# A change to a kernel

A Trainium2 kernel in Tile. Each change is traced through the code before it is run; then its result is given, and at the end why.

## The inputs

From the reference program:

~~~python
D_MODEL = 1024
BATCH = 1
SEQ = 1024
DEPTH = 1
PLE_DIM = 256
ATT_HEADS = 8
ATT_KV_HEADS = 2
HEAD_DIM = 64
ATT_WIDTH = ATT_HEADS * HEAD_DIM
KV_WIDTH = ATT_KV_HEADS * HEAD_DIM
WINDOW = 128
BLOCK_Q = 128
ROPE_THETA = 10000.0
RWKV_HEADS = 8
RWKV_HEAD = 64
RWKV_WIDTH = RWKV_HEADS * RWKV_HEAD
DECAY_LORA = 64
AAA_LORA = 64
GATE_LORA = 128
RWKV_GN_EPS = 64e-5
ATT_COLS = ATT_WIDTH + 2 * KV_WIDTH
SHIFT_COLS = 3 * RWKV_WIDTH + DECAY_LORA + AAA_LORA + GATE_LORA
GATE_COLS = 2 * D_MODEL
IN_WIDTH = ATT_COLS + SHIFT_COLS + GATE_COLS
N_GROUPS = 4
EXPERTS_PER_GROUP = 8
N_EXPERTS = N_GROUPS * EXPERTS_PER_GROUP
TOP_K = 2
D_EXPERT = 512
MOE_BLOCK = 256
NORM_EPS = 1e-6
NEG_INF = -1e30
kernel_name = "hybrid_swa_rwkv7_hiermoe_block"
~~~

The reference program's inputs, by name, type and shape:

~~~text
x: float32 [1, 1024, 1024]
p: float32 [1, 1, 1024, 256]
positions: int32 [1, 1024]
ln_mix: float32 [1, 1024]
w_in: float32 [1, 1024, 4608]
mu_shift: float32 [1, 1792]
w0: float32 [1, 512]
w_decay_up: float32 [1, 64, 512]
a0: float32 [1, 512]
w_aaa_up: float32 [1, 64, 512]
w_gate_up: float32 [1, 128, 512]
k_k: float32 [1, 512]
k_a: float32 [1, 512]
r_k: float32 [1, 512]
ln_x_w: float32 [1, 512]
ln_x_b: float32 [1, 512]
sinks: float32 [1, 8]
w_branch_att: float32 [1, 512, 1024]
w_branch_rwkv: float32 [1, 512, 1024]
w_out: float32 [1, 1024, 1024]
ln_moe: float32 [1, 1024]
w_group: float32 [1, 1024, 4]
b_group: float32 [1, 4]
w_expert: float32 [1, 1024, 32]
b_expert: float32 [1, 32]
w_gate_e: float32 [1, 32, 1024, 512]
w_up_e: float32 [1, 32, 1024, 512]
w_down_e: float32 [1, 32, 512, 1024]
ln_ple: float32 [1, 1024]
w_ple_gate: float32 [1, 1024, 1024]
w_ple_proj: float32 [1, 256, 1024]
ln_final: float32 [1024]
~~~

## The kernel

This version passes the check below. Parts that the changes do not touch are left out, as marked.

~~~python
import math
from contextlib import ExitStack
from itertools import chain
import concourse.bass as bass
import concourse.tile as tile
from concourse import mybir
from concourse._compat import with_exitstack
F32 = mybir.dt.float32
F32R = mybir.dt.float32r
I32 = mybir.dt.int32
U32 = mybir.dt.uint32
AF = mybir.ActivationFunctionType
ALU = mybir.AluOpType
AX = mybir.AxisListType
PSUM = bass.MemoryType.PSUM
DRAM = bass.MemoryType.DRAM
S = 1024
D = 1024
# ... lines 19 to 25 stand in the diff
VEC = {}
_o = 0
for _n, _c in (("ln_mix", 8), ("mu", 14), ("a0", 4), ("k_k", 4), ("k_a", 4), ("r_k", 4),
               ("ln_x_w", 4), ("ln_x_b", 4), ("ln_ple", 8), ("ln_moe", 8)):
    VEC[_n] = slice(_o, _o + _c)
    _o += _c
# ... lines 32 to 34 left out
for _n, _c in (("ident", 128), ("msk", 128), ("offm", 64), ("offt", 64), ("dm", 64), ("ind2", 2), ("i16", 256), ("tri", 128),
               ("bones", 128), ("band", 256), ("invf", 32)):
    CA[_n] = slice(_o, _o + _c)
    _o += _c
NCA = _o
CB = {}
_o = 0
for _n, _c in (("ident", 128), ("stri", 128), ("ones", 128), ("iota", 128), ("tok", 8),
               ("desc4", 4), ("desc8", 8), ("ecap", 10), ("jrow", NOV)):
    CB[_n] = slice(_o, _o + _c)
    _o += _c
NCB = _o
def _splits(c, bits, n):
    out = []
    for _ in range(n):
# ... lines 50 to 52 left out
        out.append(p)
        c -= p
    return out
class Kern:
    def __init__(self, tc, a):
        self.tc, self.nc, self.a = tc, tc.nc, a
    def mm(self, out, l, r, start=True, stop=True, skip=False):
        return self.nc.tensor.matmul(out, l, r, start=start, stop=stop, skip_group_check=skip)
# ... lines 61 to 63 left out
    def ptile(self, tag="w", bufs=None):
        return self.ps.tile([128, 512], F32, name="ps_" + tag, tag="py" if tag == "mm2" else tag, bufs=bufs or self.psb[tag])
    def blk(self, z, name, dt=F32):
        pool, n = self.big[z]
        return pool.tile([128, 4096], dt, name=name, tag="b" + z, bufs=n)
    def split_into(self, hi, lo, raw):
        self.nc.scalar.activation(hi, raw, AF.Copy)
        self.nc.vector.tensor_sub(lo, raw, hi.bitcast(F32))
    def split(self, raw, n, tag, bufs=2, shape=None):
        nc = self.nc
        shp = list(raw.shape)
        wh = self.wp.tile(shp, F32R, name=tag + "h", tag=tag + "h", bufs=bufs)
        wl = self.wp.tile(shp, F32R, name=tag + "l", tag=tag + "l", bufs=bufs)
        nc.scalar.activation(wh, raw, AF.Copy)
        nc.vector.tensor_sub(wl, raw, wh.bitcast(F32))
        return wh, wl
    def stage_a_load(self, xp):
        self.xs = []
        for t in range(8):
            x = xp.tile([128, D], F32, name="x", bufs=8)
            self.nc.sync.dma_start(x, self.a["x"][t * 128:(t + 1) * 128, :])
            self.xs.append(x)
    def stage_a(self, xp, hh, hl, hf):
# ... lines 87 to 91 left out
        sl = slice(hf * 512, hf * 512 + 512)
        for k in range(8):
# ... lines 94 to 97 left out
            nc.scalar.activation(hh[k][:, sl], p, AF.Copy, scale=g)
            nc.vector.scalar_tensor_tensor(hl[k][:, sl], p, g, hh[k][:, sl].bitcast(F32),
                                           op0=ALU.mult, op1=ALU.subtract)
    def gemm_steps(self, p, wh, wl, hh, hl, hf, nk):
        sl = slice(hf * 512, hf * 512 + 512)
        for k in range(nk):
            self.mm(p, wh[:, k, :], hh[k][:, sl], start=(k == 0), stop=False)
            self.mm(p, wh[:, k, :], hl[k][:, sl], start=False, stop=False)
            self.mm(p, wl[:, k, :], hh[k][:, sl], start=False, stop=(k == nk - 1))
            yield
    def chunk_gemm(self, wh, wl, hh, hl, hf, nk=8, tag="mm"):
        p = self.ptile(tag)
        for _ in self.gemm_steps(p, wh, wl, hh, hl, hf, nk):
            pass
        return p
    def w_cols(self, w, c0, n=128, nk=8):
        raw = self.wp.tile([128, 8, 128], F32, name="raw", tag="raw", bufs=2)
        v = raw[:, :nk, :n]
        self.nc.sync.dma_start(v, w.rearrange("(k p) n -> p k n", p=128)[:, :, c0:c0 + n])
        return v
    def w_chunks(self, w, c0, c1, nk=8):
        for c in range(c0 // 128, c1 // 128):
            wh, wl = self.split(self.w_cols(w, c * 128, nk=nk), 128, "w")
            yield c, wh, wl
    def stage_b_rwkv(self, hh, hl):
        nc = self.nc
        for c, wh, wl in self.w_chunks(self.a["w_in"], 768, 2560):
# ... lines 125 to 127 left out
            for hf in range(2):
                p = self.chunk_gemm(wh, wl, hh, hl, hf)
                t1 = self.ep.tile([128, 512], F32, name="t1", tag="ep", bufs=3)
                nc.scalar.activation(t1, p, AF.Copy, scale=om)
# ... lines 132 to 140 left out
    def qkv_out(self, c, hf, p):
        t1 = self.ep.tile([128, 512], F32, name="t1", tag="ep", bufs=3)
        self.nc.scalar.activation(t1, p, AF.Copy)
        self.nc.sync.dma_start(self.qkvd[c, :, hf * 512:hf * 512 + 512], t1)
    def stage_b_qkv(self, hh, hl, c0):
        for c, wh, wl in self.w_chunks(self.a["w_in"], c0 * 128, 768):
            for hf in range(2):
                self.qkv_out(c, hf, self.chunk_gemm(wh, wl, hh, hl, hf))
    def stage_b_gates(self, hh, hl):
# ... lines 150 to 152 left out
        for c in range(20, 36):
            wh, wl = nxt
            if c + 1 < 36:
                nxt = get(c + 1)
            for hf in range(2):
                p = self.ptile("mm")
                yield from self.gemm_steps(p, wh, wl, hh, hl, hf, 8)
                t1 = self.ep.tile([128, 512], F32, name="t1", tag="ep", bufs=3)
                nc.scalar.activation(t1, p, AF.Tanh, scale=0.5)
                nc.vector.tensor_scalar(t1, t1, 0.5, 0.5, op0=ALU.mult, op1=ALU.add)
                nc.sync.dma_start(self.gT[c - 20, :, hf * 512:hf * 512 + 512], t1)
    def fill(self, n):
        for _ in range(n):
            next(self.filler, None)
    def rope_tables(self, pool):
# ... lines 168 to 170 left out
        pi = pool.tile([128, 8], I32, name="pos_i")
# ... lines 172 to 178 left out
        nc.vector.tensor_tensor(r, pf[:, :, None].to_broadcast([128, 8, 32]),
                                invf[:, None, :].to_broadcast([128, 8, 32]), op=ALU.mult)
# ... lines 181 to 197 left out
    def att_block(self, n, ap):
        nc = self.nc
        cs = self.cos_sin
        tok = slice(n * 128, n * 128 + 128)
        cos = cs[:, n, 0, :]
        def rope(p, nh, dst_add):
# ... lines 204 to 206 left out
            nc.vector.tensor_tensor(ra, v, cos[:, None, None, :].to_broadcast([128, nh, 2, 32]), op=ALU.mult)
            for s in range(2):
                nc.vector.tensor_tensor(rb[:, :, s, :], v[:, :, 1 - s, :],
                                        cs[:, n, 1 + s, None, :].to_broadcast([128, nh, 32]), op=ALU.mult)
# ... lines 211 to 223 left out
        def kadd(ra, rb):
            f = lambda t: t.rearrange("p h s f -> p h (s f)")[:, :, None, :].to_broadcast([128, 2, 2, 64])
            nc.vector.tensor_add(kr, f(ra), f(rb))
        rope(pk[:, 0:128], 2, kadd)
        V = ap.tile([128, 128], F32, name="V", bufs=3)
        nc.scalar.activation(V, pk[:, 128:256], AF.Copy)
# ... lines 230 to 233 left out
        nc.scalar.activation(qT.rearrange("p a b -> p (a b)"), pt, AF.Copy)
# ... lines 235 to 245 left out
        for jj in range(2):
            for par in range(2):
                ps = self.ptile("c")
                rows = slice(par * 64, par * 64 + 64)
                pv = ps.rearrange("p (j k) -> p j k", j=2)[:, :, :nk]
                for j2 in range(2):
                    j = jj * 2 + j2
                    for hi, b in enumerate(halves):
                        self.mm(pv[:, j2, hi * 128:(hi + 1) * 128], qT[rows, j, :], self.kvs[n - 1 + b][0][rows, jj, :])
                dst = sm[:, jj * 2:jj * 2 + 2, par, :nk]
                nc.vector.scalar_tensor_tensor(dst, pv, 0.125, band[:, None, :].to_broadcast([128, 2, nk]),
                                               op0=ALU.mult, op1=ALU.add)
                nc.vector.tensor_reduce(mx.rearrange("p (a b) -> p a b", b=2)[:, jj * 2:jj * 2 + 2, par], dst,
                                        op=ALU.max, axis=AX.X)
# ... lines 260 to 271 left out
        py = self.ptile("py")
# ... lines 273 to 275 left out
        for j in range(4):
            pp = self.ptile("w")
            for par in range(2):
                for hi in range(len(halves)):
                    self.tr(pp[:, par * nk + hi * 128:par * nk + hi * 128 + 128],
                            sm[:, j, par, hi * 128:(hi + 1) * 128])
            PT = ap.tile([128, 512], F32, name="PT", bufs=2)
            if j % 2:
                nc.scalar.activation(PT[:, :2 * nk], pp[:, :2 * nk], AF.Copy)
            else:
                nc.vector.tensor_copy(PT[:, :2 * nk], pp[:, :2 * nk])
            g = j // 2
            for par in range(2):
                for hi, b in enumerate(halves):
                    self.mm(py[par * 64:par * 64 + 64, j * 128:(j + 1) * 128],
                            self.kvs[n - 1 + b][1][:, g * 64:(g + 1) * 64],
                            PT[:, par * nk + hi * 128:par * nk + hi * 128 + 128],
                            start=(hi == 0), stop=(hi == len(halves) - 1))
        yT = ap.tile([128, 4, 128], F32, name="yT", bufs=1)
        nc.scalar.activation(yT.rearrange("p a b -> p (a b)"), py, AF.Copy)
        nc.sync.dma_start(self.yaT.rearrange("c p t -> p c t")[:, :, tok], yT)
    def rwkv_front(self, b, rp):
        nc = self.nc
        st = {}
        tok = slice(b * 128, b * 128 + 128)
# ... lines 301 to 310 left out
        bc = lambda n: self.vec[:, VEC[n]][:, :, None].to_broadcast([128, 4, 128])
# ... lines 312 to 318 left out
        nc.scalar.activation(flat(sg), p, AF.Tanh, scale=0.5)
# ... lines 320 to 332 left out
        nc.scalar.activation(ei, pv, AF.Exp, scale=-1.0)
# ... lines 334 to 358 left out
        nc.scalar.activation(flat(na), flat(na), AF.Identity, scale=-0.5, bias=self.mhalf)
# ... lines 360 to 483 left out
    def rwkv_chunk(self, b, c, st, nxt, rp):
# ... lines 485 to 487 left out
            st["py"] = [self.ptile("py") for _ in range(2)]
# ... lines 489 to 504 left out
        nc.scalar.activation(zs, f(pz), AF.Copy)
# ... lines 506 to 509 left out
        nc.scalar.activation(svu[0:64, :, 0, :], f(pu)[0:64], AF.Copy)
        nc.vector.tensor_copy(svu[64:128, :, 1, :], f(pu)[64:128])
        last = b == 7 and c == 1
        if not last:
# ... lines 514 to 524 left out
            for par in range(2):
                h = slice(par * 64, par * 64 + 64)
                nc.vector.tensor_tensor(ns[h, :, par, :], tmp[h], fc[h].to_broadcast([64, 4, 64]), op=ALU.mult)
            nc.gpsimd.tensor_tensor(self.sm, tmp, fc.to_broadcast([128, 4, 64]), op=ALU.mult)
        for j, par, h in heads:
            self.mm(fy[par][out, j, :], ab[h, c, j, 64:128], svu[h, j, par, :], start=False, stop=j == 3, skip=True)
    def rwkv_out(self, b, st, rp):
# ... lines 532 to 537 left out
        for par in range(2):
            nc.vector.tensor_reduce(s2[:, :, par], fy[par], op=ALU.add, axis=AX.X)
        nc.vector.tensor_scalar(st8, st8, -1.0 / 64, None, op0=ALU.mult)
        for par in range(2):
            nc.vector.tensor_tensor(yc[:, :, par, :], fy[par], s2[:, :, par, None].to_broadcast([128, 4, 64]), op=ALU.add)
# ... lines 543 to 546 left out
        nc.vector.tensor_reduce(vr, sq.rearrange("p a q v -> p (a q) v"), op=ALU.add, axis=AX.X)
        nc.vector.tensor_scalar(vr, vr, 1.0 / 64, 64e-5, op0=ALU.mult, op1=ALU.add)
        vr = self.rsqrt(rp, vr, "gn")
        nc.vector.tensor_tensor(ycf, ycf, vr[:, :, None].to_broadcast([128, 8, 64]), op=ALU.mult)
# ... lines 551 to 554 left out
        for j in range(4):
            nc.scalar.activation(yT[:, j, :], p[:, j * 128:(j + 1) * 128], AF.Identity,
                                 scale=self.vec[:, VEC["ln_x_w"]][:, j:j + 1],
# ... lines 558 to 565 left out
        st = sts[b]
# ... lines 567 to 579 left out
        st = sts[0] = self.rwkv_front(0, rp)
# ... lines 581 to 603 left out
    def mixer_consts_late(self):
        nc, a = self.nc, self.a
        nc.sync.dma_start(self.ca, a["ca"])
        nc.sync.dma_start(self.sinks, a["sinks"][None, :].to_broadcast([128, 8]))
# ... lines 608 to 618 left out
    def common(self, ctx):
        nc, tc = self.nc, self.tc
        gp = ctx.enter_context(tc.tile_pool(name="glob", bufs=1))
# ... lines 622 to 628 left out
        dp = ctx.enter_context(tc.tile_pool(name="dram", bufs=1, space=DRAM))
# ... lines 630 to 637 left out
        self.x2d = dp.tile([S, D], F32, name="x2d")
        self.h2d = dp.tile([S, D], F32, name="h2d")
        self.yb = dp.tile([2 * S, D], F32, name="yb")
        self.ovt = dp.tile([NOV * CAP, 4], F32, name="ovt")
        self.ps = ctx.enter_context(tc.tile_pool(name="ps", bufs=1, space=PSUM))
        self.psb = {"mm": 2, "w": 2, "c": 2, "py": 2, "mm2": 2}
    def mixer(self):
# ... lines 645 to 647 left out
        self.wp = self.c_w.enter_context(tc.tile_pool(name="wp", bufs=1, **R))
        self.ep = self.c_w.enter_context(tc.tile_pool(name="ep", bufs=1, **R))
        c_m = ExitStack()
        self.mixer_consts(c_m.enter_context(tc.tile_pool(name="mc", bufs=1, **R)))
        ks = lambda t: [t[k // 4][:, (k % 4) * S:(k % 4 + 1) * S] for k in range(8)]
        hh = ks([self.blk("0", f"hh{i}", F32R) for i in range(2)])
        hl = ks([self.blk("0", f"hl{i}", F32R) for i in range(2)])
        with tc.tile_pool(name="xp", bufs=1) as xp:
            self.stage_a_load(xp)
            w = [(c, *self.split(self.w_cols(self.a["w_in"], c * 128), 128, "w")) for c in range(2)]
            for hf in range(2):
                self.stage_a(xp, hh, hl, hf)
                for c, wh, wl in w:
                    self.qkv_out(c, hf, self.chunk_gemm(wh, wl, hh, hl, hf))
            self.mixer_consts_late()
        with tc.tile_pool(name="qk", bufs=1) as ap:
            self.stage_b_qkv(hh, hl, 2)
# ... lines 665 to 669 left out
            self.stage_b_rwkv(hh, hl)
        with tc.tile_pool(name="rp", bufs=1) as rp:
            sts = {}
            self.filler = chain(self.stage_b_gates(hh, hl), self.lazy(self.branch_a))
# ... lines 674 to 676 left out
            for _ in self.filler:
                pass
        c_m.close()
    @staticmethod
    def lazy(f):
        yield from f()
    def load_y(self, z, src, name):
        hi, lo = self.blk(z, name + "h", F32R), self.blk(z, name + "l", F32R)
        for c in range(4):
            for h in range(2):
                sl = slice(c * S + h * 512, c * S + h * 512 + 512)
                t = self.ep.tile([128, 512], F32, name="ysp", tag="ep", bufs=3)
                self.nc.sync.dma_start(t, src[c, :, h * 512:h * 512 + 512])
                self.split_into(hi[:, sl], lo[:, sl], t)
        return tuple([t[:, c * S:c * S + S] for c in range(4)] for t in (hi, lo))
    def branch(self, name, y, br, emit, tags):
        nc = self.nc
        n = 0
        for c2 in range(4):
            raw = self.wp.tile([128, 4, 256], F32, name="raw", tag="raw", bufs=2)
            nc.sync.dma_start(raw, self.a[name].rearrange("(k p) n -> p k n", p=128)[:, :, c2 * 256:c2 * 256 + 256])
            wh, wl = self.split(raw, 256, "w")
            for i in range(2):
                c = 2 * c2 + i
                cs = slice(i * 128, i * 128 + 128)
                for h in range(2):
# ... lines 703 to 706 left out
                    yield from self.gemm_steps(p, wh[:, :, cs], wl[:, :, cs], *y, h, 4)
                    emit(c, h, g, p)
    def branch_a(self):
# ... lines 710 to 713 left out
        yield from self.branch("w_branch_att", y, 0, emit, ("mm",))
    def branch_b(self):
        y = self.load_y("1", self.yrT, "yb")
        self.mhi = [self.blk("12"[h], f"mhi{h}", F32R) for h in range(2)]
        self.mlo = [self.blk("0", f"mlo{h}", F32R) for h in range(2)]
        nc = self.nc
        def emit(c, h, g, p):
            sl = slice(c * 512, c * 512 + 512)
# ... lines 722 to 726 left out
        for _ in self.branch("w_branch_rwkv", y, 1, emit, ("mm", "c")):
            pass
    def load_wo(self):
        his, los = [], []
        v = self.a["w_out"].rearrange("(k p) n -> p k n", p=128)
        for q, z in enumerate("02"):
            lo, hi = self.blk(z, f"wol{q}", F32R), self.blk(z, f"woh{q}", F32R)
            for k in range(4):
                sl = slice(k * D, k * D + D)
                raw = self.wp.tile([128, D], F32, name="raw", tag="raw", bufs=2)
                self.nc.sync.dma_start(raw, v[:, 4 * q + k, :])
                self.split_into(hi[:, sl], lo[:, sl], raw)
                los.append(lo[:, sl])
                his.append(hi[:, sl])
        return his, los
    def rms_rstd(self, pool, x, tag, junk=None):
        nc = self.nc
        jk = junk if junk is not None else pool.tile([128, D], F32, name="jk", tag="jk", bufs=1)
        m = pool.tile([128, 1], F32, name=tag + "m", tag=tag + "m", bufs=4)
        nc.scalar.activation(jk, x, AF.Square, accum_out=m)
        nc.vector.tensor_scalar(m, m, 1.0 / D, 1e-6, op0=ALU.mult, op1=ALU.add)
        return self.rsqrt(pool, m, tag)
    def rsqrt(self, pool, m, tag, bufs=2):
# ... lines 750 to 753 left out
        ri = r.bitcast(I32)
        nc.vector.tensor_scalar(ri, m.bitcast(I32), 1, None, op0=ALU.arith_shift_right)
        nc.vector.tensor_scalar(ri, ri, -1.0, 1597463007.0, op0=ALU.mult, op1=ALU.add)
        for _ in range(3):
# ... lines 758 to 761 left out
    def w_out(self, pool, w, rt):
        nc, a = self.nc, self.a
        wh, wl = w
        tags = ("mm", "c")
        prev = None
        for i in range(NT):
            tok = slice(i * 128, i * 128 + 128)
            x = pool.tile([128, D], F32, name="x2", bufs=3)
# ... lines 770 to 772 left out
            for n in range(2):
                sl = slice(n * 512, n * 512 + 512)
                p = self.ptile(tags[n])
                for k in range(8):
                    ms = slice(k * 512 + (i % 4) * 128, k * 512 + (i % 4) * 128 + 128)
                    self.mm(p, mh[:, ms], wh[k][:, sl], start=(k == 0), stop=False)
                    self.mm(p, mh[:, ms], wl[k][:, sl], start=False, stop=False)
                    self.mm(p, ml[:, ms], wh[k][:, sl], start=False, stop=(k == 7))
# ... lines 781 to 788 left out
                    prev = i, x, self.route_norm(pool, i, x, sq), self.ptile("py")
        for q in range(2):
            self.route_logits(pool, rt, *prev, q)
    def route_consts(self, pool, keep):
        nc, a = self.nc, self.a
        self.cb = pool.tile([128, NCB], F32, name="cb")
        nc.scalar.dma_start(self.cb, a["cb"])
        self.lnm = pool.tile([128, D], F32, name="lnm")
        nc.scalar.dma_start(self.lnm, a["ln_moe"][None, :].to_broadcast([128, D]))
# ... lines 798 to 800 left out
        nc.vector.tensor_tensor(self.wr, self.wr, self.vec[:, VEC["ln_moe"]][:, :, None].to_broadcast([128, 8, 36]),
                                op=ALU.mult)
        self.br = pool.tile([128, 36], F32, name="br")
        nc.scalar.dma_start(self.br[:, 0:4], a["b_group"][None, :].to_broadcast([128, 4]))
        nc.scalar.dma_start(self.br[:, 4:36], a["b_expert"][None, :].to_broadcast([128, 32]))
        self.M = keep.tile([128, NT, 2, 32], F32, name="M")
        self.pk = keep.tile([128, NT, 2], F32, name="pk")
        self.C = pool.tile([128, NT + 1, 32], F32, name="C")
        nc.vector.memset(self.C[:, 0], 0.0)
        self.val = keep.tile([128, NT, 2, 4], F32, name="val")
        nc.vector.memset(self.val, 0.0)
        tok = self.cb[:, CB["tok"]]
# ... lines 813 to 818 stand in the diff
        m = pool.tile([128, 1], F32, name="rmm", bufs=2)
        V.tensor_add(m, sq[:, 0:1], sq[:, 1:2])
        V.tensor_scalar(m, m, 1.0 / D, 1e-6, op0=ALU.mult, op1=ALU.add)
        r = self.rsqrt(pool, m, "rm")
        h = pool.tile([128, D], F32, name="h2", bufs=2)
        V.scalar_tensor_tensor(h, x, r, self.lnm, op0=ALU.mult, op1=ALU.mult)
        nc.sync.dma_start(self.h2d[i * 128:i * 128 + 128, :], h)
        return r
    def route_logits(self, pool, rt, i, x, r, pl, q):
# ... lines 828 to 832 left out
        nc.scalar.activation(hT.rearrange("p a b -> p (a b)"), p, AF.Copy)
# ... lines 834 to 837 left out
    def route_tile(self, rt, i, r, pl):
        nc, V, cb = self.nc, self.nc.vector, self.cb
        cnt = [0]
        def t(*shape):
            cnt[0] += 1
            return rt.tile([128] + list(shape), F32, name=f"ro{cnt[0]}", bufs=2)
        L = t(36)
        V.scalar_tensor_tensor(L, pl[:, 0:36], r, self.br, op0=ALU.mult, op1=ALU.add)
        def first_max(oh, src, n):
            mx, v, vm = t(1), t(n), t(1)
            V.tensor_reduce(mx, src, op=ALU.max, axis=AX.X)
            V.scalar_tensor_tensor(v, src, mx, cb[:, CB[f"desc{n}"]], op0=ALU.is_equal, op1=ALU.mult)
            V.tensor_reduce(vm, v, op=ALU.max, axis=AX.X)
# ... lines 851 to 856 left out
        V.tensor_scalar(dg, G, gm, None, op0=ALU.subtract)
        nc.scalar.activation(dg, dg, AF.Exp, accum_out=rc[:, 0:1])
        es4, es, es2 = t(4, 8), t(8), t(8)
        V.tensor_tensor(es4, EL, ohg[:, :, None].to_broadcast([128, 4, 8]), op=ALU.mult)
        V.tensor_reduce(es, es4.rearrange("p g e -> p e g"), op=ALU.add, axis=AX.X)
# ... lines 862 to 865 left out
        V.tensor_tensor(M.rearrange("p k (g e) -> p k g e", g=4), oh[:, :, None, :].to_broadcast([128, 2, 4, 8]),
                        ohg[:, None, :, None].to_broadcast([128, 2, 4, 8]), op=ALU.mult)
# ... lines 868 to 870 left out
        self.mm(p, cb[:, CB["stri"]], M12, start=(i == 0), stop=(i == 0), skip=True)
        if i:
            self.mm(p, cb[:, CB["ones"]], self.C[:, i], start=False, skip=True)
        V.tensor_add(self.C[:, i + 1], self.C[:, i], M12)
# ... lines 875 to 882 left out
        V.tensor_tensor(vm, M[:, :, None, :].to_broadcast([128, 2, 3, 32]),
                        val[:, :, 0:3, None].to_broadcast([128, 2, 3, 32]), op=ALU.mult)
        V.tensor_tensor(mp, M, p[:, None, :].to_broadcast([128, 2, 32]), op=ALU.mult)
        pk = self.pk[:, i]
        V.tensor_reduce(pk, mp, op=ALU.add, axis=AX.X)
        for k in range(2):
            so = rt.tile([128, CAP], F32, name="so", bufs=3)
            V.tensor_scalar(so, cb[:, CB["iota"]][:, :CAP], pk[:, k:k + 1], None, op0=ALU.is_equal)
            self.mm(self.slots[:CAP, :96].rearrange("p (q e) -> p q e", q=3), so, vm[:, k],
                    start=False, stop=(i == NT - 1 and k == 1), skip=True)
    def route(self, pool, keep):
        nc, V, cb = self.nc, self.nc.vector, self.cb
        cnt = [0]
        def t(*shape):
            cnt[0] += 1
            return pool.tile([128] + list(shape), F32, name=f"rf{cnt[0]}")
        BIG = 1e6
        tt, tmp = t(96)[:CAP], t(64)[:CAP]
        V.tensor_copy(tt, self.slots[:CAP, :96])
        idx = keep.tile([128, 64], I32, name="idx")[:CAP]
        V.tensor_scalar(tmp, tt[:, 0:64], 0.0, BIG, op0=ALU.is_equal, op1=ALU.mult)
        V.scalar_tensor_tensor(idx, tt[:, 0:64], -1.0, tmp, op0=ALU.add, op1=ALU.add)
# ... lines 905 to 917 stand in the diff
            if nt[1] is None or nt[0] + n > D:
                nt[:] = 0, mo.tile([128, D], F32, name="ovt", tag="y", bufs=3)
            v = nt[1][:, nt[0]:nt[0] + n]
# ... lines 921 to 955 stand in the diff
        self.nc.gpsimd.indirect_dma_start(out=xg, out_offset=None, in_=self.h2d[:, :],
                                          in_offset=bass.IndirectOffsetOnAxis(ap=gidx, axis=0),
                                          bounds_check=S - 1, oob_is_err=False)
    def expert_rows(self, mo, xg):
        nc = self.nc
        xh = self.xt(mo, "xh")[:, :8 * CAP].rearrange("p (k t) -> p k t", k=8)
        xl = self.xt(mo, "xl")[:, :8 * CAP].rearrange("p (k t) -> p k t", k=8)
        for q in range(2):
            p = self.ptile("c")
            for k in range(4):
                c = (4 * q + k) * 128
                self.tr(p[:, k * CAP:(k + 1) * CAP], xg[:, c:c + 128])
            f = lambda t: t[:, 4 * q:4 * q + 4, :].rearrange("p a b -> p (a b)")
            p = p[:, :4 * CAP]
# ... lines 970 to 978 stand in the diff
        for q in range(2):
            self.nc.sync.dma_start(raw[:, q * h:q * h + h, :], v[:, q * h:q * h + h, :])
        return [raw]
    def pieces(self, mo, raw, n):
        nc = self.nc
# ... lines 984 to 991 stand in the diff
                yield k0 * st + i, wh[:, i, :], wl[:, i, :]
    def expert_in(self, mo, x, w):
        xh, xl = x
        p = self.ptile("mm")[:CAP]
        for k, wh, wl in self.pieces(mo, w, DE):
            self.mm(p, xh[:, k, :], wh, start=(k == 0), stop=False)
            self.mm(p, xh[:, k, :], wl, start=False, stop=False)
            self.mm(p, xl[:, k, :], wh, start=False, stop=(k == 7))
# ... lines 1000 to 1008 left out
    def expert_down(self, mo, sg, w, sidx, sw):
# ... lines 1010 to 1015 left out
        hl = mo.tile([128, 4, CAP], F32R, name="hl", bufs=2)
        fl = lambda t: t.rearrange("p a b -> p (a b)")
        nc.scalar.activation(fl(hh), p, AF.Copy)
        nc.vector.tensor_sub(fl(hl), p, fl(hh).bitcast(F32))
        pd = [self.ptile("py")[:CAP] for _ in range(2)]
        for k, wh, wl in self.pieces(mo, w, D):
            for n in range(2):
                sl = slice(n * 512, n * 512 + 512)
                self.mm(pd[n], hh[:, k, :], wh[:, sl], start=(k == 0), stop=False)
                self.mm(pd[n], hh[:, k, :], wl[:, sl], start=False, stop=False)
                self.mm(pd[n], hl[:, k, :], wh[:, sl], start=False, stop=(k == 3))
        y = mo.tile([128, D], F32, name="y", tag="y", bufs=3)[:CAP]
        nc.scalar.activation(y[:, 0:512], pd[0], AF.Copy, scale=sw)
        nc.vector.tensor_scalar(y[:, 512:1024], pd[1], sw, None, op0=ALU.mult)
        nc.gpsimd.indirect_dma_start(out=self.yb[:, :], out_offset=bass.IndirectOffsetOnAxis(ap=sidx, axis=0),
                                     in_=y, in_offset=None, bounds_check=2 * S - 1, oob_is_err=False)
    def overflow(self, mo, ov):
        nc, tc, a = self.nc, self.tc, self.a
# ... lines 1034 to 1039 stand in the diff
            nc.vector.memset(init, 1e6)
            nc.sync.dma_start(self.ovt.rearrange("(j p) q -> p j q", p=CAP), init)
            for i in range(2 * NT):
                nc.gpsimd.indirect_dma_start(
                    out=self.ovt[:, :], out_offset=bass.IndirectOffsetOnAxis(ap=self.ovi[:, i:i + 1], axis=0),
                    in_=val[:, i, :], in_offset=None, bounds_check=NOV * CAP - 1, oob_is_err=False)
            with tc.For_i(0, nov) as j:
                tab = ov.tile([CAP, 4], F32, name="ovtab")
                nc.sync.dma_start(tab, self.ovt[bass.ds(j * CAP, CAP), :])
                ti = ov.tile([CAP, 4], I32, name="ovti")
                nc.vector.tensor_scalar(ti, tab, -1.0, None, op0=ALU.add)
                ev = nc.sync.value_load(self.ej[0:1, bass.ds(j, 1)], min_val=0, max_val=NE - 1)
                def raw(n):
                    w = a[n][bass.ds(ev, 1)].rearrange("a k n -> (a k) n")
# ... lines 1054 to 1060 stand in the diff
                x = self.expert_rows(mo, xg)
                sg = self.expert_gate(mo, x, raw("w_gate_e"))
                self.expert_up(mo, x, raw("w_up_e"), sg)
                self.expert_down(mo, sg, raw("w_down_e"), ti[:, 0:1], tab[:, 2:3])
    def moe(self, mo, keep):
        nc, tc, a = self.nc, self.tc, self.a
        wg, wu, wd = (a[n] for n in ("w_gate_e", "w_up_e", "w_down_e"))
# ... lines 1068 to 1076 stand in the diff
        def gath(e):
            if e < NE:
# ... lines 1079 to 1090 stand in the diff
            if e >= EPLE:
                next(ple, None)
            if e + 1 < NE:
                x = self.expert_rows(mo, xgs[(e + 1) % 3])
                gath(e + 4)
# ... lines 1096 to 1113 stand in the diff
        for k in range(2):
            sl = slice(k * D, k * D + D)
            self.split_into(hi[:, sl], lo[:, sl], wr[:, k, :])
        yield
        for hf in range(2):
            for k in range(2):
                p = self.ptile("c")
                for i in range(4):
                    self.tr(p[:, i * 128:(i + 1) * 128], pr[:, 4 * hf + i, k * 128:(k + 1) * 128])
                sl = slice(k * S + hf * 512, k * S + hf * 512 + 512)
                nc.scalar.activation(th[:, sl], p, AF.Copy)
# ... lines 1125 to 1133 stand in the diff
    def ple_proj(self, i, n):
        th, tl, wh, wl = self.ple
        p = self.ptile("c")
        for k in range(2):
            t = slice(k * S + i * 128, k * S + i * 128 + 128)
            w = slice(k * D + n * 512, k * D + n * 512 + 512)
            self.mm(p, th[:, t], wh[:, w], start=(k == 0), stop=False)
            self.mm(p, th[:, t], wl[:, w], start=False, stop=False)
            self.mm(p, tl[:, t], wh[:, w], start=False, stop=(k == 1))
        self.nc.scalar.activation(self.pps[i][:, n * 512:n * 512 + 512], p, AF.Copy, scale=0.5)
    def tail_front(self, pool, mo, i):
        nc = self.nc
        tok = slice(i * 128, i * 128 + 128)
        x = self.xgs[i % 3]
        th, tl = self.xt(mo, "xh"), self.xt(mo, "xl")
# ... lines 1149 to 1155 stand in the diff
            p = self.ptile("w")
            for k in range(4):
                c = (4 * q + k) * 128
                self.tr(p[:, k * 128:(k + 1) * 128], x[:, c:c + 128])
            nc.scalar.activation(th[:, sl], p, AF.Copy)
            nc.vector.tensor_sub(tl[:, sl], p, th[:, sl].bitcast(F32))
            nc.scalar.activation(y[:, 0], x[:, sl], AF.Square, accum_out=m[:, q:q + 1])
        ms = pool.tile([128, 1], F32, name="rpm", bufs=2)
# ... lines 1164 to 1183 stand in the diff
            nc.vector.tensor_add(x[:, sl], x[:, sl], sg)
            nc.scalar.activation(sg, x[:, sl], AF.Square, accum_out=m[:, n:n + 1])
        ms = pool.tile([128, 1], F32, name="rfm", bufs=2)
        nc.vector.tensor_add(ms, m[:, 0:1], m[:, 1:2])
        nc.vector.tensor_scalar(ms, ms, 1.0 / D, 1e-6, op0=ALU.mult, op1=ALU.add)
        r = self.rsqrt(pool, ms, "rf")
        for n in range(2):
            sl = slice(n * 512, n * 512 + 512)
            nc.vector.scalar_tensor_tensor(x[:, sl], x[:, sl], r, lnf[:, sl], op0=ALU.mult, op1=ALU.mult)
        nc.sync.dma_start(out[tok, :], x)
# ... lines 1194 to 1220 stand in the diff
        for i in range(NT):
# ... lines 1222 to 1228 stand in the diff
        tc = self.tc
        with ExitStack() as ctx:
            self.common(ctx)
            self.big = {"0": (ctx.enter_context(tc.tile_pool(name="big0", bufs=1, side="right")), 4)}
            self.mixer()
            self.post_mixer(out)
    def post_mixer(self, out):
        tc, nc = self.tc, self.nc
        self.nraw = 0
        with ExitStack() as ctx:
            keep = ctx.enter_context(tc.tile_pool(name="keep", bufs=1))
            self.big["1"] = (ctx.enter_context(tc.tile_pool(name="big1", bufs=1)), 3)
            with tc.tile_pool(name="rt", bufs=1) as rt:
                self.route_consts(rt, keep)
                self.ident = keep.tile([128, 128], F32, name="identk")
                nc.vector.tensor_copy(self.ident, self.cb[:, CB["ident"]])
                with tc.tile_pool(name="big2", bufs=1) as b2:
                    self.big["2"] = (b2, 3)
# ... lines 1247 to 1249 left out
                    with tc.tile_pool(name="op", bufs=1, side="right") as op:
                        self.w_out(op, w, rt)
                xp = ctx.enter_context(tc.tile_pool(name="xgp", bufs=1, side="right"))
                self.xgs = [xp.tile([128, D], F32, name=f"xg{i}") for i in range(3)]
                for t in self.xgs:
                    nc.gpsimd.memset(t[:CAP], 0.0)
                with tc.tile_pool(name="ro", bufs=1) as ro:
                    self.route(ro, keep)
            mo = ctx.enter_context(tc.tile_pool(name="mo", bufs=1, side="right"))
            self.moe(mo, keep)
            with tc.tile_pool(name="tail", bufs=1) as tp:
                self.tail(tp, mo, out)
def host_consts():
# ... lines 1263 to 1267 left out
    pp = p % 64
    ca[:, CA["msk"]] = np.concatenate([pp[:, None] < t[None], pp[:, None] <= t[None]], 1)
    q = pp[:, None] // 16
# ... lines 1271 to 1276 left out
    same = (p[:, None] // 64) == (p[None] // 64)
    c0 = -0.5 * math.exp(-0.5)
    ca[:, CA["tri"]] = np.where(same, np.where(pp[:, None] <= pp[None], c0 * 0.5, -c0 * 0.5), 0.0)
# ... lines 1280 to 1283 left out
    cb = np.zeros((128, NCB), np.float32)
    cb[:, CB["ident"]] = np.eye(128)
    cb[:, CB["stri"]] = p[:, None] < p[None]
    cb[:, CB["ones"]] = 1.0
    cb[:, CB["iota"]] = p[None]
    cb[:, CB["tok"]] = p[:, None] + 128 * np.arange(8)[None]
    cb[:, CB["desc4"]] = 4.0 - np.arange(4)[None]
    cb[:, CB["desc8"]] = 8.0 - np.arange(8)[None]
    cb[:, CB["ecap"]] = float(CAP) * (1 + np.arange(10))[None]
    cb[:, CB["jrow"]] = np.arange(NOV)[None]
    return ca, cb
def host_arrays(inputs):
# ... lines 1296 to 1302 left out
    for n in VEC:
        v = g("mu_shift" if n == "mu" else n)[0]
        cols.append(v.reshape(-1, 128).T)
# ... lines 1306 to 1311 left out
    a["ca"], a["cb"] = host_consts()
    return a
INS = ["x", "p", "positions", "vec", "ca", "cb", "w_in", "w0", "w_decay_up", "w_aaa_up", "w_gate_up", "sinks",
# ... lines 1315 to 1318 left out
def kernel(**inputs):
# ... lines 1320 to 1327 left out
    out = nc.dram_tensor("out_0_dram", (1, S, D), F32, kind="ExternalOutput").ap()
# ... lines 1329 to 1332 left out
~~~

## The check

Each version is built for the chip and then run in the instruction-level simulator with its race detector on. The run must end, and the outputs must be finite and agree with the reference within bounds. A version can fail by a data race, a semaphore race, a deadlock, NaN or inf, wrong values, a read of memory that it has not written, or a refusal by the build. The simulator fills memory that was never written with NaN and refuses most reads of bytes that still belong to an earlier tile. Tile gives a tile its slot at its first write; tiles of one tag take their slots in the order in which the code first writes them, while other ready work may be reordered; a deadlock over slots is found when the kernel is built.

## Change 1, to the kernel above

~~~diff
--- before.py
+++ after.py
@@ -19,7 +19,7 @@
 NT = 8
 NE = 32
 CAP = 96
-NRAW1, EPLE, EOV = 37, 8, 20
+NRAW1, EPLE = 37, 9
 NOV = 22
 F_FR, F_PR, F_CH, F_INV = 2, 1, 2, 2
 DE = 512
@@ -813,6 +813,8 @@
         for k in range(2):
             nc.vector.tensor_scalar(self.val[:, :, k, 0], tok, 2.0, float(k + 1), op0=ALU.mult, op1=ALU.add)
             nc.vector.tensor_scalar(self.val[:, :, k, 1], tok, 1.0, None, op0=ALU.add)
+        self.jrow = keep.tile([128, NOV], F32, name="jrow")
+        nc.vector.tensor_copy(self.jrow, self.cb[:, CB["jrow"]])
         self.slots = self.ptile("py")
     def route_norm(self, pool, i, x, sq):
         nc, V = self.nc, self.nc.vector
@@ -905,13 +907,21 @@
         self.sidx, self.gidx = idx[:, 0:32], idx[:, 32:64]
         self.sw = keep.tile([128, 32], F32, name="sw")[:CAP]
         V.tensor_copy(self.sw, tt[:, 64:96])
-        self.count = keep.tile([128, 32], F32, name="count")
-        V.tensor_copy(self.count, self.C[:, NT])
-    def overflow_tables(self, mo):
+        pc = self.ptile()[:, 0:32]
+        self.mm(pc, cb[:, CB["ones"]], self.C[:, NT])
+        count, cmp, n = t(32), t(32, 10), t(1)
+        V.tensor_copy(count, pc)
+        V.tensor_tensor(cmp, count[:, :, None].to_broadcast([128, 32, 10]),
+                        cb[:, CB["ecap"]][:, None, :].to_broadcast([128, 32, 10]), op=ALU.is_gt)
+        self.nb = keep.tile([128, 32], F32, name="nb")
+        V.tensor_reduce(self.nb, cmp, op=ALU.add, axis=AX.X)
+        V.tensor_reduce(n, self.nb, op=ALU.add, axis=AX.X)
+        self.nover = keep.tile([128, 1], I32, name="nover")
+        V.tensor_copy(self.nover, n)
+    def overflow_tables(self, mo, ov):
         V = self.nc.vector
-        self.ej = mo.tile([128, NOV], I32, name="ej")
-        self.nover = mo.tile([128, 1], I32, name="nover")
-        self.ovi = mo.tile([128, 2 * NT], I32, name="ovi")
+        self.ej = ov.tile([128, NOV], I32, name="ej")
+        self.ovi = ov.tile([128, 2 * NT], I32, name="ovi")
         nt = [0, None]
         def t(*shape):
             n = math.prod(shape)
@@ -921,35 +931,27 @@
             nt[0] += n
             return v.rearrange("p (a b) -> p a b", a=shape[0]) if len(shape) == 2 else v
         BIG = 1e6
-        cmp, je, cb = t(32, 10), t(NOV, 32), t(NCB)
-        self.nc.sync.dma_start(cb, self.a["cb"])
-        pc = self.ptile("c")[:, 0:32]
-        self.mm(pc, cb[:, CB["ones"]], self.count)
-        count, nb, ost, ej, og, under = t(32), t(32), t(32), t(NOV), t(2 * NT), t(2 * NT)
-        V.tensor_copy(count, pc)
-        V.tensor_tensor(cmp, count[:, :, None].to_broadcast([128, 32, 10]),
-                        cb[:, CB["ecap"]][:, None, :].to_broadcast([128, 32, 10]), op=ALU.is_gt)
-        V.tensor_reduce(nb, cmp, op=ALU.add, axis=AX.X)
-        cur = t(32)
+        nb, cur = self.nb, t(32)
         V.tensor_copy(cur, nb)
         for sft in (1, 2, 4, 8, 16):
             nx = t(32)
             V.tensor_copy(nx[:, :sft], cur[:, :sft])
             V.tensor_add(nx[:, sft:], cur[:, sft:], cur[:, :32 - sft])
             cur = nx
+        ost, og, under, ej = t(32), t(2 * NT), t(2 * NT), t(NOV)
         V.tensor_sub(ost, cur, nb)
-        V.tensor_tensor(je, cb[:, CB["jrow"]][:, :, None].to_broadcast([128, NOV, 32]),
-                        cur[:, None, :].to_broadcast([128, NOV, 32]), op=ALU.is_ge)
-        V.tensor_reduce(ej, je, op=ALU.add, axis=AX.X)
-        V.tensor_scalar(ej, ej, 31.0, None, op0=ALU.min)
-        V.tensor_copy(self.ej, ej)
-        V.tensor_copy(self.nover, cur[:, 31:32])
         pk, mp = self.pk.rearrange("p t k -> p (t k)"), t(2 * NT, 32)
         V.tensor_tensor(mp, self.M.rearrange("p t k e -> p (t k) e"), ost[:, None, :].to_broadcast([128, 2 * NT, 32]), op=ALU.mult)
         V.tensor_reduce(og, mp, op=ALU.add, axis=AX.X)
         V.scalar_tensor_tensor(og, og, float(CAP), pk, op0=ALU.mult, op1=ALU.add)
         V.tensor_scalar(under, pk, float(CAP), BIG, op0=ALU.is_lt, op1=ALU.mult)
         V.scalar_tensor_tensor(self.ovi, og, -float(CAP), under, op0=ALU.add, op1=ALU.add)
+        je = t(NOV, 32)
+        V.tensor_tensor(je, self.jrow[:, :, None].to_broadcast([128, NOV, 32]),
+                        cur[:, None, :].to_broadcast([128, NOV, 32]), op=ALU.is_ge)
+        V.tensor_reduce(ej, je, op=ALU.add, axis=AX.X)
+        V.tensor_scalar(ej, ej, 31.0, None, op0=ALU.min)
+        V.tensor_copy(self.ej, ej)
     def xt(self, mo, n):
         return mo.tile([128, 1024], F32R, name=n, tag=n, bufs=2)
     def gather(self, xg, gidx):
@@ -970,9 +972,15 @@
             nc.scalar.activation(f(xh), p, AF.Copy)
             nc.vector.tensor_sub(f(xl), p, f(xh).bitcast(F32))
         return xh, xl
+    @staticmethod
+    def raw_pool(n):
+        if n == 7:
+            return "x"
+        n -= n > 7
+        return "0" if n % 7 > 2 or n >= NRAW1 else "1"
     def expert_raw(self, w):
         n = w.shape[1]
-        raw = self.blk("1110000"[self.nraw % 7] if self.nraw < NRAW1 else "0", "mraw").rearrange("p (k n) -> p k n", n=n)
+        raw = self.blk(self.raw_pool(self.nraw), "mraw").rearrange("p (k n) -> p k n", n=n)
         self.nraw += 1
         v = w.rearrange("(k p) n -> p k n", p=128)
         h = v.shape[1] // 2
@@ -984,8 +992,8 @@
         st = 1024 // n
         src = (r[:, k0:k0 + st, :] for r in raw for k0 in range(0, r.shape[1], st))
         for k0, r in enumerate(src):
-            wh = mo.tile([128, st, n], F32R, name="wh", tag="mwh", bufs=4)
-            wl = mo.tile([128, st, n], F32R, name="wl", tag="mwl", bufs=4)
+            wh = mo.tile([128, st, n], F32R, name="wh", tag="mwh", bufs=3)
+            wl = mo.tile([128, st, n], F32R, name="wl", tag="mwl", bufs=3)
             nc.scalar.activation(wh, r, AF.Copy)
             nc.vector.tensor_sub(wl, r, wh.bitcast(F32))
             for i in range(st):
@@ -1034,6 +1042,7 @@
         val = self.val.rearrange("p t k q -> p (t k) q")
         nov = nc.values_load(self.nover[0:1, 0:1], min_val=0, max_val=NOV - 1)
         with tc.If(nov > 0):
+            self.overflow_tables(mo, ov)
             xg = mo.tile([128, D], F32, name="ovxg", tag="y", bufs=3)[:CAP]
             nc.vector.memset(xg, 0.0)
             init = mo.tile([CAP, NOV, 4], F32, name="ovinit", tag="y", bufs=3)
@@ -1054,7 +1063,7 @@
                     v = w.rearrange("(k p) n -> p k n", p=128)
                     st = 1024 // v.shape[2]
                     for k in range(0, v.shape[1], st):
-                        t = mo.tile([128, 1024], F32, name="ovraw", tag="pgr", bufs=2).rearrange("p (k n) -> p k n", k=st)
+                        t = mo.tile([128, 1024], F32, name="ovraw", tag="y", bufs=3).rearrange("p (k n) -> p k n", k=st)
                         nc.sync.dma_start(t, v[:, k:k + st, :])
                         yield t
                 self.gather(xg, ti[:, 1:2])
@@ -1068,9 +1077,10 @@
         order = [wg[0]]
         for e in range(NE):
             order += [wu[e]] + ([wg[e + 1]] if e + 1 < NE else []) + [wd[e]]
-        raws = [self.expert_raw(w) for w in order[:7]]
+        self.big["x"] = mo, 1
+        raws = [self.expert_raw(w) for w in order[:8]]
         def raw():
-            if self.nraw < len(order):
+            if self.nraw < len(order) and self.nraw - len(raws) != 7:
                 raws.append(self.expert_raw(order[self.nraw]))
             return raws.pop(0)
         xgs = [t[:CAP] for t in self.xgs]
@@ -1079,12 +1089,12 @@
                 self.gather(xgs[e % 3], self.gidx[:, e:e + 1])
         for e in range(3):
             gath(e)
+        with tc.tile_pool(name="ov", bufs=1) as ov:
+            self.overflow(mo, ov)
         x = self.expert_rows(mo, xgs[0])
         gath(3)
         sg = self.expert_gate(mo, x, raw())
         for e in range(NE):
-            if e == EOV:
-                self.overflow_tables(mo)
             self.expert_up(mo, x, raw(), sg)
             if e == EPLE:
                 ple = self.ple_in()
@@ -1096,18 +1106,15 @@
                 nsg = self.expert_gate(mo, x, raw())
             self.expert_down(mo, sg, raw(), self.sidx[:, e:e + 1], self.sw[:, e:e + 1])
             sg = nsg
-        for _ in chain(ple, self.load_pg(mo)):
+        for _ in ple:
             pass
-        self.load_x3(0)
-        with tc.tile_pool(name="ov", bufs=1) as ov:
-            self.overflow(mo, ov)
     def ple_in(self):
         nc, a = self.nc, self.a
         raw = self.blk("1", "ppr")
         wr, pr = raw[:, 0:2048].rearrange("p (k n) -> p k n", k=2), raw[:, 2048:4096].rearrange("p (t n) -> p t n", t=8)
         nc.sync.dma_start(wr, a["w_ple_proj"].rearrange("(k p) n -> p k n", p=128))
         nc.sync.dma_start(pr, a["p"].rearrange("(t p) n -> p t n", p=128))
-        for _ in range(4):
+        for _ in range(3):
             yield
         wb, pb = self.blk("1", "wpp", F32R), self.blk("1", "pT", F32R)
         hi, lo, th, tl = (t[:, i * 2048:i * 2048 + 2048] for t in (wb, pb) for i in range(2))
@@ -1125,9 +1132,11 @@
                 nc.vector.tensor_sub(tl[:, sl], p, th[:, sl].bitcast(F32))
             yield
         self.ple = th, tl, hi, lo
-        obs = [self.blk(z, "ppo") for z in "10"]
-        self.pps = [obs[i // 4][:, i % 4 * D:i % 4 * D + D] for i in range(NT)]
+        self.pps = []
         for i in range(NT):
+            if i % 4 == 0:
+                ob = self.blk("10"[i // 4], "ppo")
+            self.pps.append(ob[:, i % 4 * D:i % 4 * D + D])
             for n in range(2):
                 self.ple_proj(i, n)
                 yield
@@ -1149,7 +1158,7 @@
         m = pool.tile([128, 2], F32, name="rpm2", bufs=2)
         for q in range(2):
             sl = slice(q * 512, q * 512 + 512)
-            y = mo.tile([128, 2, 512], F32, name="yin", tag="mwl", bufs=4)
+            y = mo.tile([128, 2, 512], F32, name="yin", tag="mwl", bufs=3)
             nc.sync.dma_start(y, self.yb.rearrange("(t k) d -> t k d", k=2)[tok, :, sl])
             nc.vector.tensor_add(x[:, sl], x[:, sl], y[:, 0])
             nc.vector.tensor_add(x[:, sl], x[:, sl], y[:, 1])
@@ -1164,20 +1173,19 @@
         nc.vector.tensor_add(ms, m[:, 0:1], m[:, 1:2])
         nc.vector.tensor_scalar(ms, ms, 4.0 / D, 4e-6, op0=ALU.mult, op1=ALU.add)
         return x, th, tl, self.rsqrt(pool, ms, "rp")
-    def tail_back(self, pool, mo, i, w, lnf, xt, pp, out):
+    def tail_back(self, pool, mo, i, lnf, xt, pp, out):
         nc = self.nc
         tok = slice(i * 128, i * 128 + 128)
         x, th, tl, r = xt
-        wh, wl = w
         m = pool.tile([128, 2], F32, name="rfm2", bufs=2)
         for n, tag in enumerate(("mm", "py")):
             sl = slice(n * 512, n * 512 + 512)
             p = self.ptile(tag)
-            for k in range(8):
+            for j, (k, wh, wl) in enumerate(self.pg):
                 ks = slice(k * 128, k * 128 + 128)
-                self.mm(p, th[:, ks], wh[k][:, sl], start=(k == 0), stop=False)
-                self.mm(p, th[:, ks], wl[k][:, sl], start=False, stop=False)
-                self.mm(p, tl[:, ks], wh[k][:, sl], start=False, stop=(k == 7))
+                self.mm(p, th[:, ks], wh[:, sl], start=(j == 0), stop=False)
+                self.mm(p, th[:, ks], wl[:, sl], start=False, stop=False)
+                self.mm(p, tl[:, ks], wh[:, sl], start=False, stop=(j == 7))
             sg = mo.tile([128, 512], F32, name="psg", tag="sg", bufs=2)
             nc.scalar.activation(sg, p, AF.Tanh, scale=r)
             nc.vector.scalar_tensor_tensor(sg, sg, 1.0, pp[:, sl], op0=ALU.add, op1=ALU.mult)
@@ -1194,27 +1202,30 @@
     def load_pg(self, mo):
         nc = self.nc
         v = self.a["w_ple_gate"].rearrange("(k p) n -> p k n", p=128)
-        self.pg = ([], [])
-        raws = []
-        for k in range(10):
-            if k < 8:
-                raws.append(mo.tile([128, D], F32, name="pgr", bufs=2))
-                nc.sync.dma_start(raws[k], v[:, k, :])
-            if k < 2:
-                continue
-            k -= 2
-            if k % 4 == 0:
-                hi, lo = (self.blk("01"[k // 4], f"pg{n}{k}", F32R) for n in "hl")
-            sl = slice(k % 4 * D, k % 4 * D + D)
+        self.pg = []
+        raws = {}
+        st = self.blk("x", "pgr")
+        KS = [4, 5, 6, 7, 0, 1, 2, 3]
+        def load(n):
+            raws[n] = st[:, n % 4 * D:n % 4 * D + D]
+            nc.sync.dma_start(raws[n], v[:, KS[n], :])
+        for n in range(4):
+            load(n)
+        for n, k in enumerate(KS):
+            if n % 4 == 0:
+                hi, lo = (self.blk("10"[n // 4], f"pg{c}{k}", F32R) for c in "hl")
+            sl = slice(n % 4 * D, n % 4 * D + D)
             g = self.vec[:, VEC["ln_ple"]][:, k:k + 1]
-            nc.scalar.activation(hi[:, sl], raws[k], AF.Copy, scale=g)
-            nc.vector.scalar_tensor_tensor(lo[:, sl], raws[k], g, hi[:, sl].bitcast(F32),
+            nc.scalar.activation(hi[:, sl], raws[n], AF.Copy, scale=g)
+            nc.vector.scalar_tensor_tensor(lo[:, sl], raws[n], g, hi[:, sl].bitcast(F32),
                                            op0=ALU.mult, op1=ALU.subtract)
-            self.pg[0].append(hi[:, sl])
-            self.pg[1].append(lo[:, sl])
-            yield
+            if n < 4:
+                load(n + 4)
+            self.pg.append((k, hi[:, sl], lo[:, sl]))
     def tail(self, pool, mo, out):
         nc, a = self.nc, self.a
+        self.load_x3(0)
+        self.load_pg(mo)
         lnf = mo.tile([128, D], F32, name="lnf", tag="y", bufs=3)
         fr = {0: self.tail_front(pool, mo, 0)}
         nc.sync.dma_start(lnf, a["ln_final"][None, :].to_broadcast([128, D]))
@@ -1222,7 +1233,7 @@
             if i + 1 < NT:
                 self.load_x3(i + 1)
                 fr[i + 1] = self.tail_front(pool, mo, i + 1)
-            self.tail_back(pool, mo, i, self.pg, lnf, fr.pop(i), self.pps[i], out)
+            self.tail_back(pool, mo, i, lnf, fr.pop(i), self.pps[i], out)
     def load_x3(self, i):
         self.nc.sync.dma_start(self.xgs[i % 3], self.x2d[i * 128:i * 128 + 128, :])
     def run(self, out):
~~~

### Trace

1. The diff in order.
 - Constants: `EPLE` goes from 8 to 9 and `EOV` is gone.
 - `route_consts`: new `jrow` in `keep`.
 - `route`: count matmul in a `w` bank, then `nb` and `nover` in `keep`.
 - `overflow_tables`: takes `ov`, holds `ej` and `ovi`, reads `nb` and `jrow`, and reorders its scratch.
 - `raw_pool`/`expert_raw`: raw 7 goes to tag `bx` (`mo`, one slot), and later raws shift by one.
 - `pieces`: `mwh` and `mwl` go from 4 slots to 3. `yin` follows.
 - `overflow`: runs before the experts, calls `overflow_tables` inside the `If`, and puts `ovraw` on tag `y`.
 - `moe`: preloads 8 raws and skips one refill.
 - `ple_in`: 3 idle yields instead of 4, and `ppo` tiles made inside the loop.
 - `load_pg`: stages through `bx`, K order 4..7 then 0..3. `tail_back` follows `self.pg`, and `tail` makes the loads.

2. Space. `mo` gains 16 KiB (`bx`). It loses 2 x 4 KiB (`pgr`), 4 KiB of `mwh`, 4 KiB of `mwl`, and the small `ej`, `nover`, `ovi`. The big terms cancel. `keep` swaps `count` for `jrow`, `nb` and `nover`, a few hundred bytes even when padded. `ov` grows by two small tiles. No overflow of SBUF follows.

3. New names. `jrow` is written by `V.tensor_copy(self.jrow, self.cb[:, CB["jrow"]])` before `rt` closes. `nb` is written by a `tensor_reduce` over all 128 rows. `nover` comes from `n` with a cast to I32, and row 0 is what `values_load` reads. The ones-matmul puts the column total in every row. The old `cur[:, 31:32]`, a prefix sum of `nb`, equals the new sum. Closed.

4. Overflow scratch. `t()` fills `cur` 32 + 5 x 32 = 192, then 32 + 16 + 16 + 22 gives 278, and `mp` of 512 gives 790. `je` of 704 would pass 1024, so a second `y` tile opens. Then come `ovxg`, `ovinit`, and per trip `ovraw` and `y`. The first two are dead after the tables and `ovinit` after its DMA, so only `ovxg` stays live and two slots rotate. Tile orders these accesses. No stall here.

5. Refill indices. Eight raws are preloaded. Pops 0..6 emit 8..14. At pop 7, `self.nraw - len(raws)` is 15 - 8 = 7, so nothing is emitted. Pop 8 emits 15, and from there pop k emits k+7. Pools: 8 maps to 7%7=0, "1", the slot of raw 0. Raws 36 and 37 map to 35 and 36, "1". Raw 38 maps to 37 and goes to "0". From 38 on every raw shares the four `b0` slots. The last is 95, emitted at pop 88. `up(e)` pops 1+3e, `gate(e+1)` pops 2+3e, `down(e)` pops 3+3e.

6. PLE start. At e=9 `up` pops 28, then `ppr` is written, then 36 and 37 are emitted at pops 29 and 30. The third idle yield is at e=11. The fourth `next`, e=12, writes `wpp` after raws 36 (`down(11)`) and 37 (`up(12)`) were consumed in code. Does `wpp`, which reads `ppr`, need `ppr`'s slot? Slots come from a free pool, and raw 36's slot serves. `pT` gets raw 37's. Closed.

7. PLE projections. The `yield` after the transposes stands inside `for hf`, one per half: e=13 and e=14. `ple_proj(0,0)` is at e=15, one projection per expert, so i=4, n=0 is at e=23 and i=4, n=1 at e=24. The first `ppo` tile lies in `b1` and takes `ppr`'s slot. The second lies in `b0`, and its first write is the evacuation of `ple_proj(4,0)`.

8. What does that `b0` slot wait for? At e=23 `up` pops 70 and emits raw 77 before `next(ple, None)`. In code order `b0` is first written by ..., 74, 75, 76, 77, `ppo`. With four slots, `ppo` needs one of 74..77 released. Raw 74 is 2+3*24, the gate weight of expert 25, popped at e=24. Raws 75, 76 and 77 are consumed later still.

9. What does raw 74's release need? Its readers are the copies in `pieces`. The gate weight has n=512, so `st` is 2 and 8/2 = 4 pieces, each taking one `mwh` and one `mwl` slot. With 4 slots all four pieces could be copied out before any gate matmul ran. With `bufs=3` pieces 0..2 fill the tag, and piece 3 waits for the matmuls that read piece 0. Those need `xh` of expert 25.

10. Can `expert_rows` for 25 run? It is traced at e=24 after the projection and takes `self.ptile("c")`, a tag of 2 slots. Order of first writes in `c`: (4,0) at e=23, two tiles of rows 24, (4,1) at e=24, two tiles of rows 25. (4,0) holds one slot until its evacuation into `pps[4]`. Rows 24 pass one after the other through the other slot, which (4,1) then takes. (4,1) also evacuates into `pps[4]`, columns 512..1023, the same `ppo` tile. Both `c` slots now wait for `ppo`.

11. The cycle: `ppo` waits for a `b0` slot, first freed by raw 74. Raw 74 waits for piece 3's copy, which waits for an `mwh` slot. That slot waits for gate 25's first matmuls, those for rows 25, and rows 25 for a `c` slot held by projections (4,0) and (4,1), which wait for `ppo`.

12. Can reordering break it? Rows 25 cannot overtake (4,1) within tag `c`, `ppo` cannot overtake raw 77 within `b0`, and pieces of raw 75 come after those of raw 74 in `mwh`. Moving the `blk` call changes nothing, since the slot is given at the first write. The earlier version had the same order at e=23 and e=24. Its fourth `mwh`/`mwl` slot was the one exit, and this diff takes it away.

13. Remaining places. `load_pg` reuses `bx` after raw 7 is consumed, and `load(n + 4)` overwrites a quarter after its two readers. The `b1` and `b0` tiles of the gate weight come when `wpp`, `pT`, `ppr` and the raws are done. `tail_back` uses j for start and stop and k for the rows, so the sum is unchanged.

14. Weighing: steps 2 to 6 and 13 give no fault. Steps 8 to 12 give a cycle over slots, present on every schedule and independent of data. The forecast is that the build finds a deadlock around the second `ppo` tile at experts 23 to 25.

Verdict before the run: it deadlocks (chance of passing: 7 in 100).

### Result

The version deadlocked.

~~~text
DeadlockException: Deadlock detected!
Tile pgh4_15381 (needed by I-15383, InstActivation from kernel.py::1219) is waiting for a slot of tag 'b1' of pool 'big1' (bufs=3); all of that tag's slots are held by pT_11949, ppo_12492, wpp_11948.
Tile ppo_13917 (needed by I-13925, InstActivation from kernel.py::1152) is waiting for a slot of tag 'b0' of pool 'big0' (bufs=4); all of that tag's slots are held by mraw_13694, mraw_13766, mraw_13812, mraw_13872.
Tile wh_14157 (needed by I-14159, InstActivation from kernel.py::997) is waiting for a slot of tag 'mwh' of pool 'mo' (bufs=3); all of that tag's slots are held by wh_14127, wh_14137, wh_14147.
Tile ps_c_14106 (needed by I-14107, InstMatmult from kernel.py::63) is waiting for a slot of tag 'c' of pool 'ps' (bufs=2); all of that tag's slots are held by ps_c_13918, ps_c_14096.
If the tiles on a line above must be live at the same time, raise bufs= for their tag or give some of them another tag.
  line 1340, in kernel: with tile.TileContext(nc) as tc:
~~~

## Trying a fix

Steps 8 to 11 found it. `ppo_13917` waits for `b0` behind four `mraw` tiles, raws 74 to 77. `wh_14157` is the fourth piece of raw 74 against `bufs=3`. `ps_c_14106`, rows 25, waits behind projections (4,0) and (4,1). `pgh4_15381` merely waits behind these.

~~~diff
--- before.py
+++ after.py
@@ -1136,5 +1136,5 @@
         for i in range(NT):
             if i % 4 == 0:
-                ob = self.blk("10"[i // 4], "ppo")
+                ob = self.blk("1x"[i // 4], "ppo")
             self.pps.append(ob[:, i % 4 * D:i % 4 * D + D])
             for n in range(2):
@@ -1205,5 +1205,5 @@
         self.pg = []
         raws = {}
-        st = self.blk("x", "pgr")
+        st = self.blk("0", "pgr")
         KS = [4, 5, 6, 7, 0, 1, 2, 3]
         def load(n):
~~~

The second `ppo` takes `bx`, idle since raw 7 was consumed, so both projections leave their `c` banks without waiting for an expert's weights. That `ppo` lives to the end, so `pgr` must move: `b0` then holds `pgr` and two gate tiles, three of four slots, and `b1` holds the first `ppo` and two, three of three. No space is added. The risk is a later fault in the tail or in the moved overflow, which the deadlock hid. Chance of passing: 86 in 100.

The patched version passed the check.

The run confirms that no deadlock remains and that outputs agree in the check; the patched version was not run on a chip. The patch cures the fault for the check: the second `ppo` no longer queues behind raws in `b0`. It gives up `bx` as the staging tile of `load_pg`, whose first loads now wait for a `b0` slot. The two hunks were tested only together. The printed code shows no other place that needs mending.

## Why change 1 failed

What decides the case is the rule stated with the check: a tile gets its slot at its first write, and the tiles of one tag are first written in code order. A PSUM tile whose evacuation needs such a slot keeps its bank until then.

Before the change, `bufs=4` for `mwh` and `mwl` let all four pieces of a gate weight be copied out before any matmul ran, so a `b0` slot came free.

On a chip. The build stops while the instructions are being ordered, so no program exists and nothing reaches a chip.

The trace in hindsight. The cause was reached before the run, decided by steps 8 to 11. Step 9 leans partly on `expert_gate`, whose body is left out; `expert_in` is printed, and the message confirms a fourth piece waiting while three hold the slots. That no reordering breaks the cycle, as step 12 claims, rests on the stated rule of code order within a tag; the message shows that the ordering which the build tried found no way out. Step 5 gives `down(e)` as pop 3+3e, which fails for the last expert: no gate weight follows it, so `down(31)` is pop 95. The cycle does not depend on this.

The failing build stopped before it could test all of step 13. The patched version was built and passed with the tail, though with `pgr` in `b0` instead of `bx`. Whether its run entered the overflow branch is not shown.

To carry over. When a change lowers `bufs` of a staging tag, count the pieces of one weight against the new number. Then check whether work that waits for a tile queued behind that weight holds slots, in PSUM or in SBUF, that the weight's matmuls need, directly or through the work that feeds them.
